# A change to a kernel

A Trainium2 kernel in Tile for eight cores. Each change is traced through the code before it is run; then its result is given, and at the end why.

## The inputs

From the reference program:

~~~python
D_MODEL = 1024
BATCH = 1
SEQ = 1024
DEPTH = 1
HEAD_DIM = 64
ATTN_HEADS_PER_GROUP = 8
DILATED_GROUPS = ((128, 1), (512, 4), (2048, 16))
N_GROUPS = 3
ATTN_WIDTH = ATTN_HEADS_PER_GROUP * HEAD_DIM
N_ATTN_HEADS = N_GROUPS * ATTN_HEADS_PER_GROUP
QBLOCK = 128
N_BUCKETS = 32
MAX_DISTANCE = 2048
RWKV_HEADS = 8
RWKV_HEAD_SIZE = 64
RWKV_WIDTH = RWKV_HEADS * RWKV_HEAD_SIZE
DECAY_LORA = 64
AAA_LORA = 64
GN_EPS = 64e-5
RMS_EPS = 1e-6
QKV_COLS = 3 * N_GROUPS * ATTN_WIDTH
OFF_ATTN_GATE = QKV_COLS
OFF_RWKV = OFF_ATTN_GATE + ATTN_WIDTH
RWKV_SHIFT_COLS = 3 * RWKV_WIDTH + DECAY_LORA + AAA_LORA
OFF_RWKV_GATE = OFF_RWKV + RWKV_SHIFT_COLS
OFF_MERGE = OFF_RWKV_GATE + RWKV_WIDTH
IN_COLS = OFF_MERGE + 2 * D_MODEL
kernel_name = "hybrid_dilated_attn_rwkv7_gated_merge"
_drawn_inputs = setup_float32
def setup_float32(seed: int = 0) -> dict:
    key = jax.random.key(0)
    ks = jax.random.split(key, 20)
    f32 = jnp.float32
    nrm = lambda k, shape: jax.random.normal(k, shape, f32)
    L = DEPTH
    return {
        "x": nrm(ks[0], (BATCH, SEQ, D_MODEL)),
        "pre_norm_gain": 1.0 + 0.05 * nrm(ks[1], (L, D_MODEL)),
        "w_in": nrm(ks[2], (L, D_MODEL, IN_COLS)) * D_MODEL ** -0.5,
        "rel_bias": 0.5 * nrm(ks[3], (N_BUCKETS, N_ATTN_HEADS)),
        "rwkv_shift_mix": jax.random.uniform(ks[4], (L, RWKV_SHIFT_COLS), f32),
        "rwkv_w0": jax.random.uniform(ks[5], (L, RWKV_WIDTH), f32, -6.0, 1.0),
        "rwkv_w_up": nrm(ks[6], (L, DECAY_LORA, RWKV_WIDTH)) * 0.5 * DECAY_LORA ** -0.5,
        "rwkv_a0": 0.5 * nrm(ks[7], (L, RWKV_WIDTH)),
        "rwkv_a_up": nrm(ks[8], (L, AAA_LORA, RWKV_WIDTH)) * 0.5 * AAA_LORA ** -0.5,
        "rwkv_k_k": 0.85 + 0.05 * nrm(ks[9], (L, RWKV_WIDTH)),
        "rwkv_k_a": 1.0 + 0.05 * nrm(ks[10], (L, RWKV_WIDTH)),
        "rwkv_r_k": 0.1 * nrm(ks[11], (L, RWKV_HEADS, RWKV_HEAD_SIZE)),
        "rwkv_ln_w": 1.0 + 0.05 * nrm(ks[12], (L, RWKV_WIDTH)),
        "rwkv_ln_b": 0.01 * nrm(ks[13], (L, RWKV_WIDTH)),
        "w_up_attn": nrm(ks[14], (L, ATTN_WIDTH, D_MODEL)) * ATTN_WIDTH ** -0.5,
        "w_up_rwkv": nrm(ks[15], (L, RWKV_WIDTH, D_MODEL)) * RWKV_WIDTH ** -0.5,
        "w_out": nrm(ks[16], (L, D_MODEL, D_MODEL)) * D_MODEL ** -0.5,
        "post_norm_gain": 1.0 + 0.05 * nrm(ks[17], (L, D_MODEL)),
    }
def setup_float32(seed=0):
    import zlib
    import numpy as np
    out = dict(_drawn_inputs(seed))
    spreads = {}
    factors = {'rwkv_w_up': 3.391, 'rwkv_ln_b': 8.0}
    for name, (base, spread) in spreads.items():
        noise = np.random.default_rng([zlib.crc32(name.encode()), seed]).standard_normal(out[name].shape)
        drawn = base * np.exp(spread * noise) if base else spread * noise
        out[name] = __import__('jax').numpy.asarray(drawn.astype(out[name].dtype))
    for name, factor in factors.items():
        out[name] = (out[name] * factor).astype(out[name].dtype)
    return out
def setup_inputs():
    return {k: jnp.asarray(v).astype(jnp.bfloat16) for k, v in setup_float32(0).items()}
~~~

## The kernel

This version passes the check below. Parts that the changes do not touch are left out, as marked.

~~~python
import math
from collections import deque
from contextlib import ExitStack
import ml_dtypes
import numpy as np
import concourse.bass as bass
from concourse import mybir
from concourse.kernels.custom_comms import mesh
from concourse.libnrt import PhysicalAddress, logical_to_physical_core_id
from concourse.replica_groups import get_dma_mask_from_physical
AF = mybir.ActivationFunctionType
ALU = mybir.AluOpType
AX = mybir.AxisListType
BF = mybir.dt.bfloat16
F32 = mybir.dt.float32
RG = [list(range(8))]
CORES = ("core_a", "core_b", "hbm")
T = 1024
QKV = 4608
OFF_GATE = 4608
OFF_RWKV = 5120
OFF_RGATE = 6784
OFF_MERGE = 7296
DIL = (1, 4, 16)
NEG = -1e30
# ... lines 26 to 40 left out
def _bucket(dist):
    d = np.maximum(np.asarray(dist), 0)
    ratio = np.log(np.maximum(d, 1).astype(np.float32) / 16) / np.float32(math.log(2048 / 16))
    large = np.minimum(16 + (ratio * 16).astype(np.int32), 31)
    return np.where(d < 16, d, large).astype(np.int32)
def _constants():
    eye = np.eye(128, dtype=np.float32)
# ... lines 48 to 50 left out
    mask_t = np.tile(np.concatenate([strict, incl], axis=1), (2, 1))
    mask_p = np.tile(strict.T, (2, 1))
    eye2 = np.tile(np.eye(64, dtype=np.float32), (2, 1))
    cen = np.tile(np.eye(64, dtype=np.float32) - 1.0 / 64, (2, 1))
# ... lines 55 to 81 left out
def kernel(tc, ins, outs):
    nc = tc.nc
    cst_np, hot_np = _constants()
    NCST = cst_np.shape[1]
# ... lines 86 to 88 left out
    vec_d = nc.dram_tensor("relvec", [1, 3 * 384], BF)
# ... lines 90 to 93 left out
    PS = bass.MemoryType.PSUM
    with tc.tile_pool(name="sb", bufs=1) as sb, tc.tile_pool(name="pr", bufs=4, space=PS) as pr_, tc.tile_pool(
        name="pp", bufs=2, space=PS
    ) as pp_, tc.tile_pool(name="pa", bufs=2, space=PS) as pa_:
        def st(shape, dt, name, tag=None):
            return sb.tile(shape, dt, name=name, tag=tag or name)
        def psum(pool, tag):
            def make(name, dt=F32):
                return pool.tile([128, 512 if dt == F32 else 1024], dt, name=name, tag=tag)
            return make
        prt, ppt, pat = psum(pr_, "pr"), psum(pp_, "pp"), psum(pa_, "pa")
        mm = nc.tensor.matmul
        pid = nc.sync.partition_id()
        def cols(off):
            return bass.ds(pid * 64 + off, 64)
        def c8(t):
            return t[:].rearrange("p (c t) -> p c t", c=8)
        I32 = mybir.dt.int32
        order = ExitStack()
        def rsqrt(dst, src, name):
            n = src.shape[1]
            half, sh, y, t = (st([128, n], d, name + s_) for d, s_ in ((F32, "h"), (I32, "i"), (F32, "y"), (F32, "t")))
            nc.vector.tensor_scalar(sh[:], src.bitcast(I32), 1, None, ALU.logical_shift_right)
            nc.vector.tensor_scalar(half[:], src, -0.5, None, ALU.mult)
            nc.vector.tensor_scalar(y[:].bitcast(I32), sh[:], -1, 0x5F3759DF, ALU.mult, ALU.add)
            for it in range(3):
                nc.vector.tensor_tensor(t[:], y[:], y[:], ALU.mult)
                nc.vector.tensor_tensor(t[:], t[:], half[:], ALU.mult)
                nc.vector.scalar_tensor_tensor(dst if it == 2 else y[:], t[:], 1.5, y[:], ALU.add, ALU.mult)
# ... lines 123 to 125 left out
        mhalf = st([128, 16], F32, "mhalf")
# ... lines 127 to 136 left out
        def take(n):
            o_[0] += n
            return cst[:, o_[0] - n : o_[0]]
        eye, flip, mask_t, mask_p, eye2, cen = (take(n) for n in (128, 128, 128, 64, 64, 64))
        sel1, exp1, sel2, exp2, mkm, selb = (take(n) for n in (64, 32, 8, 16, 384, 384))
        prm = st([10, 64], BF, "prm")
        NR = 10
# ... lines 144 to 173 left out
        lam = st([128, 8, 65], F32, "lam")
# ... lines 175 to 232 left out
        def hT(kt, half):
            return hq[kt // 2][:, 4 * half : 4 * half + 4, 128 * (kt % 2) : 128 * (kt % 2) + 128]
# ... lines 235 to 278 left out
        rkb = st([128, 64], BF, "rkb")
        nc.vector.tensor_copy(out=rkb[:], in_=pf[:, 4:5].to_broadcast([128, 64]))
        def P(j):
            return pf[:, j : j + 1]
        lo, hi = H = [slice(0, 64), slice(64, 128)]
        def each(fn, q=None):
            for c in range(8) if q is None else range(4 * q, 4 * q + 4):
                for hf in range(2):
                    fn(c, H[hf])
        def bc(ap, n, m=8):
            return ap.unsqueeze(1).to_broadcast([128, m, n])
        def c4(t):
            return t[:].rearrange("p (c t) -> p c t", c=4)
        def blk_(t, b):
            return t[:, 128 * b : 128 * b + 128]
        q01 = st([128, T], BF, "q01")
# ... lines 295 to 313 left out
        jobs = deque()
        def fill(n):
            for _ in range(min(n, len(jobs))):
                jobs.popleft()[1]()
        def upto(key):
            while any(k == key for k, _ in jobs):
                fill(1)
        def add(key, pool, name, steps, done):
            box = {}
            def run(n):
                if n == 0:
                    box["ps"] = pool(name)
                steps(n, box["ps"])
                if n == 7:
                    done(box["ps"])
            for n in range(8):
                jobs.append((key, lambda n=n: run(n)))
        def add_pair(j, a, b, pools=(ppt, ppt)):
            def make(half):
                def steps(kt, ps):
                    mm(ps[:], w_p[:, j, kt, :], hT(kt, half), start=kt == 0, stop=kt == 7)
                def done(ps):
                    evac(a[0], ps[lo, :], a[1], half, a[2])
                    evac(b[0], ps[hi, :], b[1], half, b[2])
                return steps, done
            for half in range(2):
                add(f"p{j}", pools[half], f"p_p{j}", *make(half))
        def add_fold(key, w, done):
            def steps(kt, ps):
                for half in range(2):
                    mm(ps[64 * half : 64 * half + 64, :], w(kt), hT(kt, half), start=kt == 0, stop=kt == 7)
            add(key, ppt, "p_" + key, steps, done)
        def add_gates(q):
            def steps(n, ps):
                d = n // 2
                for kt in range(4 * (n % 2), 4 * (n % 2) + 4):
                    mm(
                        blk_(ps, d),
                        w_m[q][:, kt, 128 * d : 128 * d + 128],
                        hown[:, kt, :],
                        start=kt == 0,
                        stop=kt == 7,
                    )
            def done(ps):
                nc.scalar.activation(tg[:, 4 * q : 4 * q + 4, :], c4(ps), AF.Tanh, scale=0.5)
            add(f"g{q}", ppt, "p_g", steps, done)
        zt = st([128, 512], BF, "zt", tag="sq")
        zs = st([128, 512], BF, "zs")
        zsh = st([128, 512], BF, "zsh", tag="fk")
        lz = st([128, 512], BF, "lz", tag="bb")
        def zr_done(ps):
            nc.scalar.activation(zt[:], ps[:], AF.Tanh, scale=0.5)
            nc.vector.scalar_tensor_tensor(zs[:], zt[:], 1.0, ps[:], ALU.add, ALU.mult)
            nc.gpsimd.tensor_scalar(zsh[:], zs[:], 0.5, None, ALU.mult)
            nc.gpsimd.tensor_scalar(lz[:], zs[:], P(20), None, ALU.mult)
        v0f = st([128, 512], BF, "v0f", tag="ta")
        def v0_done(ps):
            nc.scalar.activation(v0f[:], ps[:], AF.Copy)
        zas = st([64, T], BF, "zas")
        zat = st([128, 512], BF, "zat", tag="fk2")
        def za_done(ps):
            nc.scalar.activation(zat[:], ps[:], AF.Tanh, scale=0.5)
            for hf in range(2):
                nc.vector.scalar_tensor_tensor(
                    zas[:, 512 * hf : 512 * hf + 512], zat[H[hf], :], 1.0, ps[H[hf], :], ALU.add, ALU.mult
                )
        add_pair(0, (q01[lo], 0, 0.125), (q01[hi], 1, 0.125), (ppt, pat))
        add_pair(1, (k0z[lo], 0, None), (k1z[hi], 1, None))
        add_pair(2, (q2z[lo], 2, 0.125), (k2z[lo], 2, None))
        add_pair(3, (vp[lo], 1, None), (vp[hi], 2, None))
        add_fold("zr", lambda kt: w_f[:, kt, 3, :], zr_done)
        add_fold("v0", lambda kt: w_v0[:, kt, :], v0_done)
        add_gates(2)
        add_gates(3)
        add_fold("za", lambda kt: w_f[:, kt, 4, :], za_done)
        add_gates(0)
        add_gates(1)
        hk = st([128, 3, 2, 256], BF, "hk")
        pgb = st([128, 1024], BF, "pgb")
        def make_bias():
            rows = st([1, 3 * 384], BF, "rows1", tag="PT")
            for g in range(3):
                ps = pat("p_vec")
                mm(ps[0:1, 0:384], tab[:, 0:1], hot[:, 384 * g : 384 * g + 384], start=True, stop=True)
                nc.scalar.activation(rows[:, 384 * g : 384 * g + 384], ps[0:1, 0:384], AF.Copy)
            nc.sync.dma_start(out=vec_d[:, :], in_=rows[:])
            nc.vector.tensor_copy(out=hk[0:1, 0, 0, 0:1], in_=rk[0:1, 0:1])
            nc.vector.memset(hk[:, 0:2, 0, 0:128], NEG)
            hsrc = vec_d[0:1, 0:256].copy()
            src = bass.AP(tensor=hsrc.tensor, offset=hsrc.offset, ap=[[1, 128], [384, 3], [1, 256]])
            nc.sync.dma_start(out=hk[:, :, 1, :], in_=src)
            src = bass.AP(tensor=hsrc.tensor, offset=hsrc.offset + 128, ap=[[1, 128], [384, 2], [1, 128]])
            nc.sync.dma_start(out=hk[:, 0:2, 0, 128:256], in_=src)
            nc.sync.dma_start(out=hk[0:64, 2, 1, 0:64], in_=neg_d[:, :])
            for j in range(4):
                nc.sync.dma_start(
                    out=w_m[j][:],
                    in_=wv[:, :, OFF_MERGE + 512 * j : OFF_MERGE + 512 * j + 512],
                )
            for j, n in enumerate(("w_up_attn", "w_up_rwkv")):
                nc.sync.dma_start(out=w_u[:, j], in_=ins[n][0].rearrange("(k p) d -> p k d", p=128))
            nc.sync.dma_start(out=pgb[:], in_=ins["post_norm_gain"][0:1, :].to_broadcast([128, 1024]))
        order.enter_context(tc.manual_schedule(engines={mybir.EngineType.PE}))
        pk, pr, pv = ppt("p_k"), ppt("p_r"), pat("p_v")
        for k0 in (0, 2, 4, 6):
            for j, ps in ((1, pk), (0, pr), (2, pv)):
                for kt in range(k0, k0 + 2):
                    for half in range(2):
                        mm(ps[64 * half : 64 * half + 64, :], w_f[:, kt, j, :], hT(kt, half), start=kt == 0, stop=kt == 7)
        def mix_fold(ps, j, name):
            t = st([128, 512], BF, name)
            nc.scalar.activation(t[:], ps[:], AF.Copy, scale=P(11 + j))
            e = st([128, 1], F32, name + "e")
            nc.scalar.activation(e[64:128, :], ps[0:64, 511:512], AF.Copy, scale=pf[0:64, 5 + j : 6 + j])
            nc.vector.scalar_tensor_tensor(
                t[:, 1:512], ps[:, 0:511], P(5 + j), t[:, 1:512], ALU.mult, ALU.add
            )
            nc.vector.tensor_tensor(t[64:128, 0:1], t[64:128, 0:1], e[64:128, :], ALU.add)
            return t
# ... lines 433 to 436 left out
        nc.scalar.activation(low[0:64, :], low[0:64, :], AF.Tanh)
        psw, psa = prt("p_w"), prt("p_a")
        for r0, ps in ((0, psw), (64, psa)):
            for half in range(2):
                mm(
                    ps[64 * half : 64 * half + 64, :],
                    up2[r0 : r0 + 64, :],
                    low[r0 : r0 + 64, 512 * half : 512 * half + 512],
                    start=True,
                    stop=True,
                )
        fill(7)
        order.enter_context(tc.manual_schedule(engines={mybir.EngineType.PE, mybir.EngineType.DVE}))
        kx = mix_fold(pk, 1, "kx")
        thw = st([128, 512], F32, "thw")
        nc.scalar.activation(thw[:], psw[:], AF.Tanh, bias=P(15), scale=0.5)
        sq = st([128, 512], BF, "sq")
        nc.scalar.activation(sq[:], kx[:], AF.Square, scale=P(2))
        ta = st([128, 512], BF, "ta")
        nc.scalar.activation(ta[:], psa[:], AF.Tanh, bias=P(16), scale=0.5)
        pss = [prt("p_ss0"), prt("p_ss1")]
        for n in range(8):
            h0 = 64 * (n // 4)
            c0 = 128 * (n % 4)
            mm(pss[n // 4][:, n % 4 : n % 4 + 1], sq[h0 : h0 + 64, c0 : c0 + 128], ones[h0 : h0 + 64, 0:1], start=True, stop=True)
        fill(6)
        nc.vector.tensor_scalar(lam[:, :, 1:65], c8(thw), 1.0, None, ALU.add)
        Lp = st([128, 8, 65], F32, "Lp")
        nc.vector.tensor_tensor_scan(
            Lp[:].rearrange("p c t -> p (c t)"),
            smask[:].rearrange("p c t -> p (c t)"),
            lam[:].rearrange("p c t -> p (c t)"),
            0.0,
            ALU.mult,
            ALU.add,
        )
        e_in = st([128, 512], BF, "e_in")
        e_ex = st([128, 512], BF, "e_ex")
        e_ng = st([128, 512], BF, "e_ng")
        wc = st([128, 8], F32, "wc")
        nc.scalar.activation(c8(e_ng), Lp[:, :, 1:65], AF.Exp, scale=-C1)
        nc.scalar.activation(c8(e_ex), Lp[:, :, 0:64], AF.Exp, scale=C1)
        nc.scalar.activation(c8(e_in), Lp[:, :, 1:65], AF.Exp, scale=C1)
        nc.scalar.activation(wc[:], Lp[:, :, 64], AF.Exp, scale=C1)
        ssf = st([128, 8], F32, "ssf")
        for hf in range(2):
            nc.vector.tensor_scalar(ssf[:, 4 * hf : 4 * hf + 4], pss[hf][:, 0:4], 1e-24, None, ALU.max)
        rnf = st([128, 8], F32, "rnf")
        rsqrt(rnf[:], ssf[:], "rn")
        rnb = st([128, 8], BF, "rnb")
        nc.vector.tensor_copy(out=rnb[:], in_=rnf[:])
        psn = prt("p_rn")
        for n in range(8):
            h0 = 64 * (n // 4)
            c0 = 128 * (n % 4)
            mm(
                psn[h0 : h0 + 64, c0 : c0 + 128],
                rnb[:, n : n + 1].to_broadcast([128, 64]),
                eye,
                start=True,
                stop=True,
            )
        an = st([128, 512], BF, "an", tag="sq")
        ang = st([128, 512], BF, "ang", tag="bb")
        kn = st([128, 512], BF, "kn")
        bt = st([128, 8, 64], BF, "bt")
        ar = st([128, 8, 128], BF, "ar")
        nc.vector.tensor_scalar(an[:], ta[:], -0.5, -0.5, ALU.mult, ALU.add)
        nc.vector.tensor_tensor(ang[:], an[:], e_ng[:], ALU.mult)
        nc.vector.scalar_tensor_tensor(kn[:], kx[:], P(17), psn[:], ALU.mult, ALU.mult)
        nc.vector.tensor_tensor(bt[:], c8(kn), c8(ang), ALU.mult)
        ahead = nc.vector.tensor_tensor(ar[:, :, 0:64], c8(kn), c8(e_ex), ALU.mult)
        order.close()
        order.enter_context(tc.manual_schedule(engines={mybir.EngineType.PE}))
        nc.sync.dma_start(out=w_v0[:], in_=wv[:, :, cols(3072)])
        nc.sync.dma_start(out=w_f[:, :, 3, :], in_=wv[:, :, cols(OFF_RGATE)])
        nc.sync.dma_start(out=w_f[:, :, 4, :], in_=wv[:, :, cols(OFF_GATE)])
        with tc.issue_after(ahead.ins):
            rx = mix_fold(pr, 0, "rx")
            nc.vector.tensor_tensor(ar[:, :, 64:128], c8(rx), c8(e_in), ALU.mult)
            fk = st([128, 512], BF, "fk")
            nc.vector.tensor_scalar(fk[:], ta[:], P(18), P(19), ALU.mult, ALU.add)
            k2 = st([128, 512], BF, "k2")
            nc.vector.tensor_tensor(k2[:], kx[:], fk[:], ALU.mult)
            kt_ = st([128, 8, 64], BF, "kt_")
            nc.vector.tensor_tensor(kt_[:], c8(k2), c8(e_ng), ALU.mult)
            vx = mix_fold(pv, 2, "vx")
            rk = st([128, 512], BF, "rk")
            nc.vector.tensor_tensor(rk[:], rx[:], k2[:], ALU.mult)
        fill(5)
        Pn = st([128, 8, 64], BF, "Pn")
        ABb = st([128, 8, 128], BF, "ABb")
        ABk = st([128, 8, 128], BF, "ABk")
        Ws = [st([128, 8, 128], BF, f"W{n}", tag=f"W{n}") for n in range(2)]
        Ps = [Pn, st([128, 8, 64], BF, "Pc1")]
        TT = st([128, 8, 64], BF, "TT")
        bkT = st([128, 2, 8, 64], BF, "bkT")
        aR = st([128, 8, 128], BF, "aR")
        vT = st([128, 8, 64], BF, "vT")
        for q in range(2):
            s4 = slice(4 * q, 4 * q + 4)
            ps = c8(prt("p_P"))
            each(lambda c, h: mm(ps[h, c % 4, :], ar[h, c, 0:64], bt[h, c, :], start=True, stop=True), q)
            each(lambda c, h: mm(ps[h, 4 + c % 4, :], bt[h, c, :], ar[h, c, 0:64], start=True, stop=True), q)
            nc.vector.tensor_tensor(Pn[:, s4], ps[:, 0:4], bc(mask_p, 64, 4), ALU.mult)
            nc.vector.tensor_tensor(ABb[:, s4, 0:64], ps[:, 4:8], bc(mask_t[:, 0:64], 64, 4), ALU.mult)
        def side0():
            tok = prt("p_tok", BF)
            t = tok[:].rearrange("p (q c t) -> p q c t", q=2, c=8)
            each(lambda c, h: nc.tensor.transpose(t[h, 0, c, :], bt[h, c, :], eye[h, h]))
            each(lambda c, h: nc.tensor.transpose(t[h, 1, c, :], ar[h, c, 0:64], eye[h, h]))
            nc.scalar.activation(bkT[:, 0], t[:, 0], AF.Copy)
            nc.scalar.activation(aR[:, :, 0:64], t[:, 1], AF.Copy)
        def side1():
            ps = c8(prt("p_B"))
            each(lambda c, h: mm(ps[h, c, :], bt[h, c, :], ar[h, c, 64:128], start=True, stop=True))
            nc.vector.tensor_tensor(ABb[:, :, 64:128], ps, bc(mask_t[:, 64:128], 64), ALU.mult)
        def side2():
            for q in range(2):
                ps = c4(prt("p_K"))
                each(lambda c, h: mm(ps[h, c % 4, :], kt_[h, c, :], ar[h, c, :], start=True, stop=True), q)
                nc.vector.tensor_tensor(ABk[:, 4 * q : 4 * q + 4], ps, bc(mask_t, 128, 4), ALU.mult)
        def side3():
            tok = prt("p_tok", BF)
            t = tok[:].rearrange("p (q c t) -> p q c t", q=2, c=8)
            each(lambda c, h: nc.tensor.transpose(t[h, 0, c, :], kt_[h, c, :], eye[h, h]))
            nc.scalar.activation(bkT[:, 1], t[:, 0], AF.Copy)
            pv = prt("p_vc")
            each(lambda c, h: mm(c8(pv)[h, c, :], vx[h, 64 * c : 64 * c + 64], cen[h, :], start=True, stop=True))
            nc.scalar.activation(vT[:], c8(pv), AF.Copy)
        def side4():
            pR = prt("p_R")
            each(lambda c, h: mm(c8(pR)[h, c, :], ABk[h, c, 0:64], vT[h, c, :], start=True, stop=True))
            nc.scalar.activation(aR[:, :, 64:128], c8(pR), AF.Copy)
        sides = [side0, side1, side2, side3, side4, None]
        for lv in range(6):
            W, W2 = Ws[(lv + 1) % 2], Ws[lv % 2]
            Pc, Pc2 = Ps[lv % 2], Ps[(lv + 1) % 2]
            for q in range(2):
                s4 = slice(4 * q, 4 * q + 4)
                if lv == 0:
                    nc.vector.tensor_tensor(W2[:, s4, 64:128], ABb[:, s4, 0:64], bc(eye2, 64, 4), ALU.add)
                    pn = c8(prt("p_n"))
                    each(lambda c, h: mm(pn[h, c % 4, :], ABb[h, c, 0:64], Pc[h, c, :], start=True, stop=True), q)
                    each(lambda c, h: mm(pn[h, 4 + c % 4, :], Pc[h, c, :], ABb[h, c, 0:64], start=True, stop=True), q)
                    nc.vector.tensor_copy(out=Pc2[:, s4], in_=pn[:, 0:4])
                    nc.scalar.activation(W2[:, s4, 0:64], pn[:, 4:8], AF.Copy)
                elif lv < 5:
                    pw_, pq_ = c4(prt("p_W")), c8(prt("p_q"))
                    each(lambda c, h: mm(pw_[h, c % 4, :], Pc[h, c, :], W[h, c, :], start=True, stop=True), q)
                    each(lambda c, h: mm(pq_[h, c % 4, :], W[h, c, 0:64], Pc[h, c, :], start=True, stop=True), q)
                    if lv < 4:
                        nc.scalar.activation(W2[:, s4, 0:64], pw_[:, :, 0:64], AF.Copy)
                    nc.vector.tensor_tensor(W2[:, s4, 64:128], pw_[:, :, 64:128], W[:, s4, 64:128], ALU.add)
                    nc.scalar.activation(Pc2[:, s4], pq_[:, 0:4], AF.Copy)
                else:
                    pt_ = c8(prt("p_T"))
                    each(lambda c, h: mm(pt_[h, c % 4, :], Pc[h, c, :], W[h, c, 64:128], start=True, stop=True), q)
                    nc.vector.tensor_tensor(TT[:, s4], pt_[:, 0:4], W[:, s4, 64:128], ALU.add)
                if q == 0 and sides[lv]:
                    sides[lv]()
                if q == 1:
                    fill(3)
            if lv == 0:
                make_bias()
        GH = st([128, 8, 128], BF, "GH")
        for q in range(2):
            pG = c4(prt("p_G"))
            each(lambda c, h: mm(pG[h, c % 4, :], TT[h, c, :], aR[h, c, :], start=True, stop=True), q)
            if q == 0:
                nc.scalar.activation(GH[:, 0:4], pG, AF.Copy)
            else:
                nc.vector.tensor_copy(out=GH[:, 4:8], in_=pG)
        fill(3)
        MT = st([128, 8, 128], BF, "MT")
        dup = lambda ap: ap.unsqueeze(1).to_broadcast([64, 2, 64])
        for q in range(2):
            pM = c4(prt("p_M"))
            def trans(c, h):
                o = pM[h, c % 4, :].rearrange("p (d t) -> p d t", d=2)
                mm(o, GH[h, c, 0:64], dup(bkT[h, 0, c, :]), start=True, stop=False)
                mm(o, eye2[h, :], dup(eye2[h, :]), start=False, stop=True)
            each(trans, q)
            nc.scalar.activation(MT[:, 4 * q : 4 * q + 4, :], pM, AF.Copy)
        fill(1)
        pN, pQ = prt("p_N"), prt("p_Q")
        def trans2(c, h):
            mm(c8(pN)[h, c, :], bkT[h, 0, c, :], GH[h, c, 64:128], start=True, stop=False)
            mm(c8(pN)[h, c, :], bkT[h, 1, c, :], vT[h, c, :], start=False, stop=True)
        each(trans2)
        NW = st([128, 8, 64], F32, "NW", tag="Lp")
        nc.vector.tensor_tensor(NW[:], c8(pN), wc[:].unsqueeze(2).to_broadcast([128, 8, 64]), ALU.mult)
        each(lambda c, h: mm(c8(pQ)[h, c, :], GH[h, c, 0:64], ABb[h, c, 64:128], start=True, stop=True))
        upto("p2")
        qs = (q01, q01, q2z)
        ks = (k0z, k1z, k2z)
        mcb = st([128, 24], BF, "mcb")
        nmf = st([128, 24], F32, "nmf")
        pt = [st([128, 8, 256], BF, "pt0"), st([128, 8, 256], BF, "pt1"), st([128, 8, 128], BF, "pt2")]
        def scores(g, ck, pool):
            ps = pool("p_s")
            if g < 2:
                n, wd = 2, 256
                other = g == 0 and ck > 0
                bias = hk[:, 0, 1:2, :].to_broadcast([128, 2, 256]) if other else hk[:, g]
            else:
                n, wd = 4, 128
                bias = hk[:, 2, 1:2, 0:128].to_broadcast([128, 4, 128])
            p3 = ps[:].rearrange("p (e k) -> p e k", e=n)
            mm(p3, flip, bias, start=True, stop=False)
            first = []
            for e in range(n):
                blk = n * ck + e
                q = blk_(qs[g], blk)
                first.append(g == 2 or (blk == 0 if g == 0 else blk % 2 == 0))
                if not first[-1]:
                    mm(p3[:, e, 0:128], q, blk_(ks[g], blk - 1), start=False, stop=False)
                mm(p3[:, e, wd - 128 : wd], q, blk_(ks[g], blk), start=False, stop=e == n - 1)
            c0 = 8 * g + n * ck
            nc.vector.tensor_reduce(nmf[:, c0 : c0 + n], p3, AX.X, ALU.max, negate=True)
            for e in range(n):
                w0 = wd - 128 if first[e] else 0
                nc.scalar.activation(
                    pt[g][:, n * ck + e, w0:wd], p3[:, e, w0:wd], AF.Exp, bias=nmf[:, c0 + e : c0 + e + 1]
                )
        chunks = deque((g, ck) for g in range(3) for ck in range(4 if g < 2 else 2))
        pools = deque([pat, pat, prt, pat, pat, prt, pat, pat, prt, pat])
        Z = st([128, 16, 64], BF, "Z")
        nc.gpsimd.tensor_copy(out=Z[0:1, 0, 0:1], in_=rnf[0:1, 0:1])
        nc.gpsimd.memset(Z[:], 0.0)
        pZ = prt("p_Z")
        for n in range(15):
            c, h2 = n % 8, H[(n + 1) // 8]
            mm(c8(pZ)[:, c, :], MT[:, c, :], Z[:, n, :], start=True, stop=True)
            h = H[n // 8]
            nc.vector.scalar_tensor_tensor(
                Z[h2, n + 1, :], c8(pZ)[h, c, :], wc[h, c : c + 1], NW[h, c, :], ALU.mult, ALU.add
            )
            if chunks:
                scores(*chunks.popleft(), pools.popleft())
                fill(1)
            else:
                fill(2)
        one = st([128, 1], F32, "one")
        nc.vector.tensor_scalar(one[64:128, :], Z[64:128, 15, 0:1], 0.0, 1.0, ALU.mult, ALU.add)
        nc.vector.tensor_scalar(one[0:64, :], Z[0:64, 7, 0:1], 0.0, 1.0, ALU.mult, ALU.add)
        QT = st([128, 8, 64], BF, "QT", tag="Pn")
        nc.vector.scalar_tensor_tensor(QT[:], c8(pQ), one[:], ar[:, :, 64:128], ALU.mult, ALU.add)
        nc.vector.tensor_scalar(mcb[:], nmf[:], -1.0, None, ALU.mult)
        l1 = st([128, 8, 8], BF, "l1")
        nc.vector.tensor_tensor(
            l1[:], mcb[:, 8:16].unsqueeze(2).to_broadcast([128, 8, 8]), sel1.rearrange("p (b n) -> p b n", b=8), ALU.mult
        )
        l2 = st([128, 8, 8], BF, "l2")
        nc.vector.tensor_tensor(l2[:], mcb[:, 16:24].unsqueeze(2).to_broadcast([128, 8, 8]), bc(sel2, 8), ALU.mult)
        pm = pat("p_m")
        pm3 = pm[0:8, 0:384].rearrange("p (g t) -> p g t", g=3)
        mm(pm3[:, 0, :], mcb[:, 0:8], eye, start=True, stop=False)
        for r in range(4):
            for b in range(2):
                mm(
                    pm3[:, 1, :].rearrange("p (c r) -> p r c", r=4)[:, r, :],
                    l1[:, 2 * r + b, :],
                    exp1,
                    start=False,
                    stop=False,
                )
        for j in range(8):
# ... lines 705 to 716 left out
        for n in range(3):
            mm(pw3[:, n, :], selb[0:8, 128 * n : 128 * n + 128], m8[:], start=True, stop=True)
        mm(pw[:, 384:392], m8[:], eye[0:8, 0:8], start=True, stop=True)
        mkv = st([128, 3, 128], BF, "mkv")
        nc.vector.tensor_tensor(mkv[:], pw3, mkm.rearrange("p (n t) -> p n t", n=3), ALU.mult)
        ma = st([128, 24], F32, "ma")
        nc.vector.tensor_copy(out=ma[:, 0:8], in_=pw[:, 384:392])
        nc.vector.tensor_reduce(
            ma[:, 8:16].rearrange("p (r b) -> p r b", r=4),
            mkv[:, 0:2].rearrange("p b (c r) -> p r b c", r=4),
            AX.X,
            ALU.add,
        )
        nc.vector.tensor_reduce(ma[:, 16:24], mkv[:, 2].rearrange("p (c j e) -> p j c e", c=8, j=8), AX.XY, ALU.add)
        wd_ = st([128, 24], F32, "wd_")
        nc.vector.tensor_tensor(wd_[:], nmf[:], ma[:], ALU.add)
        wg = st([128, 24], F32, "wg")
        nc.scalar.activation(wg[:], wd_[:], AF.Exp, scale=-1.0)
        diag = st([128, 24, 128], BF, "diag")
        for n in range(24):
            if n % 5 in (1, 3):
                nc.scalar.activation(diag[:, n, :], eye, AF.Copy, scale=wg[:, n : n + 1])
            else:
                nc.vector.tensor_scalar(diag[:, n, :], eye, wg[:, n : n + 1], None, ALU.mult)
        upto("zr")
        pY = prt("p_Y")
        y3 = c8(pY)
        def yout(c, h):
            mm(y3[h, c, :], QT[h, c, :], Z[h, c + (8 if h.start else 0), :], start=True, stop=False)
            mm(y3[h, c, :], ABb[h, c, 64:128], GH[h, c, 64:128], start=False, stop=False)
            mm(y3[h, c, :], ABk[h, c, 64:128], vT[h, c, :], start=False, stop=True)
        each(yout)
        ysq = st([128, 8, 64], F32, "ysq", tag="lam")
        var, var2, rsd = (st([128, 8], F32, n) for n in ("var", "var2", "rsd"))
        yn = st([128, 8, 64], BF, "yn", tag="e_ng")
        og = st([128, 512], BF, "og", tag="e_ex")
        nc.scalar.activation(ysq[:], y3, AF.Square)
        nc.vector.tensor_reduce(var[:], ysq[:], AX.X, ALU.add)
        nc.vector.tensor_scalar(var2[:], var[:], 1.0 / 64, 64e-5, ALU.mult, ALU.add)
        rsqrt(rsd[:], var2[:], "rs")
        nc.vector.tensor_tensor(yn[:], y3, rsd[:].unsqueeze(2).to_broadcast([128, 8, 64]), ALU.mult)
        fill(4)
        pS = prt("p_S")
        for h in H:
            mm(pS[h, :], rkb[h, :], rk[h, :], start=True, stop=True)
        bz = st([128, 512], BF, "bz", tag="e_in")
        nc.vector.tensor_tensor(bz[:], vx[:], pS[:], ALU.mult)
        nc.vector.scalar_tensor_tensor(bz[:], bz[:], P(9), zsh[:], ALU.add, ALU.mult)
        us = []
        def exchange(j, sd):
            nm = "ra"[j]
            rc = st([128, 8, 128], BF, "recv_" + nm, tag="ABb" if j == 0 else "ABk")
            mesh.tile_mesh_alltoall_device(tc, rc[0:64], sd[:].rearrange("p (s f) -> p s f", s=8), replica_groups=RG)
            v4 = rc[:].rearrange("p (k e) t -> p k e t", e=2)
            nc.vector.tensor_copy(out=v4[64:128, :, 0, :], in_=v4[0:64, :, 1, :])
            u = st([128, 8, 128], BF, "u_" + nm, tag=f"W{j}")
            us.append((u, v4))
        def finish(j):
            u, v4 = us[j]
            nm = "ra"[j]
            for hf in range(2):
                ps = ppt("p_y" + nm)
                for d in range(4):
                    dt = 4 * hf + d
                    for k in range(4):
                        mm(blk_(ps, d), w_u[:, 1 - j, k, 128 * dt : 128 * dt + 128], v4[:, k, 0, :], start=k == 0, stop=k == 3)
                d4 = slice(4 * hf, 4 * hf + 4)
                t0 = 8 * (1 - j) + 4 * hf
                nc.vector.scalar_tensor_tensor(u[:, d4], tg[:, t0 : t0 + 4], 1.0, c4(ps), ALU.add, ALU.mult)
                if j == 1:
                    nc.vector.tensor_tensor(u[:, d4], u[:, d4], us[0][0][:, d4], ALU.add)
        items = []
        for g in range(3):
            for kb in range(8):
                two = (kb < 7) if g == 0 else (g == 1 and kb % 2 == 0)
                items += [(g, kb, kb + n) for n in range(2 if two else 1)]
        PT = st([128, 35, 128], BF, "PT")
        def weighted(i0):
            ps = (prt if (i0 // 4) % 2 else pat)("p_pt")
            part = items[i0 : i0 + 4]
            for n, (g, kb, qb) in enumerate(part):
                if g == 2:
                    lhs = pt[2][:, qb, :]
                else:
                    lhs = pt[g][:, qb, 128:256] if qb == kb else pt[g][:, qb, 0:128]
                mm(blk_(ps, n), lhs, diag[:, 8 * g + qb, :], start=True, stop=True)
            n = len(part)
            dst, src_ = PT[:, i0 : i0 + n, :], c4(ps)[:, 0:n]
            if (i0 // 4) % 2:
                nc.scalar.activation(dst, src_, AF.Copy)
            else:
                nc.vector.tensor_copy(out=dst, in_=src_)
        weighted(0)
        fill(2)
        weighted(4)
        fill(2)
        send = st([64, T], BF, "send")
        pO = prt("p_O", BF)
        each(lambda c, h: nc.tensor.transpose(pO[h, 64 * c : 64 * c + 64], yn[h, c, :], eye[h, h]))
        nc.vector.tensor_tensor(og[:], pO[:, 0:512], lz[:], ALU.mult)
        for hf in range(2):
            nc.vector.tensor_tensor(send[:, 512 * hf : 512 * hf + 512], og[H[hf], :], bz[H[hf], :], ALU.add)
        exchange(0, send)
        for i0 in range(8, 35, 4):
            weighted(i0)
            fill(1)
        upto("p3")
        upto("v0")
        t0, t12 = pat("p_vt", BF), pat("p_vt", BF)
        for b in range(4):
            nc.tensor.transpose(blk_(t0, b), blk_(v0f, b), eye)
        for b in range(8):
            nc.tensor.transpose(blk_(t12, b), blk_(vp, b), eye)
        t0 = t0[:, 0:512].rearrange("p (b f t) -> p f b t", b=4, f=2)
        t12 = t12[:].rearrange("p (b f t) -> p f b t", b=8, f=2)
        nc.scalar.activation(vaug[0][:, :, 0:64].rearrange("p (f b) t -> p f b t", f=2), t0, AF.Copy)
        nc.scalar.activation(vaug[1][:, :, 0:64], t12[:, 0], AF.Copy)
        nc.vector.tensor_copy(out=vaug[2][:, :, 0:64], in_=t12[:, 1])
        upto("za")
        upto("g3")
        w_o = []
        for n, t_ in enumerate(("w_m2", "w_m3")):
            w_o.append(st([128, 4, 1024], BF, f"w_o{n}", tag=t_))
            nc.sync.dma_start(
                out=w_o[n][:], in_=ins["w_out"][0].rearrange("(k p) d -> p k d", p=128)[:, 4 * n : 4 * n + 4, :]
            )
        pv = [prt("p_o0"), prt("p_o1")]
        todo = [[], []]
        for n, (g, kb, qb) in enumerate(items):
            lhs = vaug[g][:, kb, :]
            if g == 0:
                todo[qb // 4].append((blk_(pv[qb // 4], qb % 4), lhs, PT[:, n, :]))
            elif g == 1:
                o = pv[qb % 2][:].rearrange("p (i r) -> p r i", r=4)[:, qb // 2, :]
# ... lines 851 to 944 left out
~~~

## The check

Each version is built for the chip and then run in the instruction-level simulator with its race detector on. The run must end, and the outputs must be finite and agree with the reference within bounds. A version can fail by a data race, a semaphore race, a deadlock, NaN or inf, wrong values, a read of memory that it has not written, or a refusal by the build. The simulator fills memory that was never written with NaN and refuses most reads of bytes that still belong to an earlier tile. Tile gives a tile its slot at its first write; tiles of one tag take their slots in the order in which the code first writes them, while other ready work may be reordered; a deadlock over slots is found when the kernel is built.

## Change 1, to the kernel above

~~~diff
--- before.py
+++ after.py
@@ -445,7 +445,7 @@
                     start=True,
                     stop=True,
                 )
-        fill(7)
+        fill(4)
         order.enter_context(tc.manual_schedule(engines={mybir.EngineType.PE, mybir.EngineType.DVE}))
         kx = mix_fold(pk, 1, "kx")
         thw = st([128, 512], F32, "thw")
@@ -459,7 +459,7 @@
             h0 = 64 * (n // 4)
             c0 = 128 * (n % 4)
             mm(pss[n // 4][:, n % 4 : n % 4 + 1], sq[h0 : h0 + 64, c0 : c0 + 128], ones[h0 : h0 + 64, 0:1], start=True, stop=True)
-        fill(6)
+        fill(9)
         nc.vector.tensor_scalar(lam[:, :, 1:65], c8(thw), 1.0, None, ALU.add)
         Lp = st([128, 8, 65], F32, "Lp")
         nc.vector.tensor_tensor_scan(
@@ -505,24 +505,10 @@
         nc.vector.tensor_tensor(ang[:], an[:], e_ng[:], ALU.mult)
         nc.vector.scalar_tensor_tensor(kn[:], kx[:], P(17), psn[:], ALU.mult, ALU.mult)
         nc.vector.tensor_tensor(bt[:], c8(kn), c8(ang), ALU.mult)
-        ahead = nc.vector.tensor_tensor(ar[:, :, 0:64], c8(kn), c8(e_ex), ALU.mult)
-        order.close()
-        order.enter_context(tc.manual_schedule(engines={mybir.EngineType.PE}))
+        nc.vector.tensor_tensor(ar[:, :, 0:64], c8(kn), c8(e_ex), ALU.mult)
         nc.sync.dma_start(out=w_v0[:], in_=wv[:, :, cols(3072)])
         nc.sync.dma_start(out=w_f[:, :, 3, :], in_=wv[:, :, cols(OFF_RGATE)])
         nc.sync.dma_start(out=w_f[:, :, 4, :], in_=wv[:, :, cols(OFF_GATE)])
-        with tc.issue_after(ahead.ins):
-            rx = mix_fold(pr, 0, "rx")
-            nc.vector.tensor_tensor(ar[:, :, 64:128], c8(rx), c8(e_in), ALU.mult)
-            fk = st([128, 512], BF, "fk")
-            nc.vector.tensor_scalar(fk[:], ta[:], P(18), P(19), ALU.mult, ALU.add)
-            k2 = st([128, 512], BF, "k2")
-            nc.vector.tensor_tensor(k2[:], kx[:], fk[:], ALU.mult)
-            kt_ = st([128, 8, 64], BF, "kt_")
-            nc.vector.tensor_tensor(kt_[:], c8(k2), c8(e_ng), ALU.mult)
-            vx = mix_fold(pv, 2, "vx")
-            rk = st([128, 512], BF, "rk")
-            nc.vector.tensor_tensor(rk[:], rx[:], k2[:], ALU.mult)
         fill(5)
         Pn = st([128, 8, 64], BF, "Pn")
         ABb = st([128, 8, 128], BF, "ABb")
@@ -547,24 +533,34 @@
             each(lambda c, h: nc.tensor.transpose(t[h, 1, c, :], ar[h, c, 0:64], eye[h, h]))
             nc.scalar.activation(bkT[:, 0], t[:, 0], AF.Copy)
             nc.scalar.activation(aR[:, :, 0:64], t[:, 1], AF.Copy)
+        fk, k2, rk = (st([128, 512], BF, n) for n in ("fk", "k2", "rk"))
+        kt_ = st([128, 8, 64], BF, "kt_")
+        mixed = {}
         def side1():
+            rx = mixed["r"] = mix_fold(pr, 0, "rx")
+            nc.vector.tensor_tensor(ar[:, :, 64:128], c8(rx), c8(e_in), ALU.mult)
             ps = c8(prt("p_B"))
             each(lambda c, h: mm(ps[h, c, :], bt[h, c, :], ar[h, c, 64:128], start=True, stop=True))
             nc.vector.tensor_tensor(ABb[:, :, 64:128], ps, bc(mask_t[:, 64:128], 64), ALU.mult)
         def side2():
+            nc.vector.tensor_scalar(fk[:], ta[:], P(18), P(19), ALU.mult, ALU.add)
+            nc.vector.tensor_tensor(k2[:], kx[:], fk[:], ALU.mult)
+            nc.vector.tensor_tensor(kt_[:], c8(k2), c8(e_ng), ALU.mult)
             for q in range(2):
                 ps = c4(prt("p_K"))
                 each(lambda c, h: mm(ps[h, c % 4, :], kt_[h, c, :], ar[h, c, :], start=True, stop=True), q)
                 nc.vector.tensor_tensor(ABk[:, 4 * q : 4 * q + 4], ps, bc(mask_t, 128, 4), ALU.mult)
         def side3():
+            vx = mixed["v"] = mix_fold(pv, 2, "vx")
             tok = prt("p_tok", BF)
             t = tok[:].rearrange("p (q c t) -> p q c t", q=2, c=8)
             each(lambda c, h: nc.tensor.transpose(t[h, 0, c, :], kt_[h, c, :], eye[h, h]))
             nc.scalar.activation(bkT[:, 1], t[:, 0], AF.Copy)
-            pv = prt("p_vc")
-            each(lambda c, h: mm(c8(pv)[h, c, :], vx[h, 64 * c : 64 * c + 64], cen[h, :], start=True, stop=True))
-            nc.scalar.activation(vT[:], c8(pv), AF.Copy)
+            pvc = prt("p_vc")
+            each(lambda c, h: mm(c8(pvc)[h, c, :], vx[h, 64 * c : 64 * c + 64], cen[h, :], start=True, stop=True))
+            nc.scalar.activation(vT[:], c8(pvc), AF.Copy)
         def side4():
+            nc.vector.tensor_tensor(rk[:], mixed["r"][:], k2[:], ALU.mult)
             pR = prt("p_R")
             each(lambda c, h: mm(c8(pR)[h, c, :], ABk[h, c, 0:64], vT[h, c, :], start=True, stop=True))
             nc.scalar.activation(aR[:, :, 64:128], c8(pR), AF.Copy)
@@ -596,7 +592,7 @@
                 if q == 0 and sides[lv]:
                     sides[lv]()
                 if q == 1:
-                    fill(3)
+                    fill(2)
             if lv == 0:
                 make_bias()
         GH = st([128, 8, 128], BF, "GH")
@@ -627,6 +623,8 @@
         NW = st([128, 8, 64], F32, "NW", tag="Lp")
         nc.vector.tensor_tensor(NW[:], c8(pN), wc[:].unsqueeze(2).to_broadcast([128, 8, 64]), ALU.mult)
         each(lambda c, h: mm(c8(pQ)[h, c, :], GH[h, c, 0:64], ABb[h, c, 64:128], start=True, stop=True))
+        QT = st([128, 8, 64], BF, "QT", tag="Pn")
+        nc.vector.tensor_tensor(QT[:], c8(pQ), ar[:, :, 64:128], ALU.add)
         upto("p2")
         qs = (q01, q01, q2z)
         ks = (k0z, k1z, k2z)
@@ -677,11 +675,18 @@
                 fill(1)
             else:
                 fill(2)
-        one = st([128, 1], F32, "one")
-        nc.vector.tensor_scalar(one[64:128, :], Z[64:128, 15, 0:1], 0.0, 1.0, ALU.mult, ALU.add)
-        nc.vector.tensor_scalar(one[0:64, :], Z[0:64, 7, 0:1], 0.0, 1.0, ALU.mult, ALU.add)
-        QT = st([128, 8, 64], BF, "QT", tag="Pn")
-        nc.vector.scalar_tensor_tensor(QT[:], c8(pQ), one[:], ar[:, :, 64:128], ALU.mult, ALU.add)
+        pY = prt("p_Y")
+        y3 = c8(pY)
+        def yout(c, h):
+            mm(y3[h, c, :], QT[h, c, :], Z[h, c + (8 if h.start else 0), :], start=True, stop=False)
+            mm(y3[h, c, :], ABb[h, c, 64:128], GH[h, c, 64:128], start=False, stop=False)
+            mm(y3[h, c, :], ABk[h, c, 64:128], vT[h, c, :], start=False, stop=True)
+        each(yout)
+        ysq = st([128, 8, 64], F32, "ysq", tag="lam")
+        var, var2, rsd = (st([128, 8], F32, n) for n in ("var", "var2", "rsd"))
+        yn = st([128, 8, 64], BF, "yn", tag="e_ng")
+        og = st([128, 512], BF, "og", tag="e_ex")
+        nc.scalar.activation(ysq[:], y3, AF.Square)
         nc.vector.tensor_scalar(mcb[:], nmf[:], -1.0, None, ALU.mult)
         l1 = st([128, 8, 8], BF, "l1")
         nc.vector.tensor_tensor(
@@ -738,30 +743,6 @@
                 nc.scalar.activation(diag[:, n, :], eye, AF.Copy, scale=wg[:, n : n + 1])
             else:
                 nc.vector.tensor_scalar(diag[:, n, :], eye, wg[:, n : n + 1], None, ALU.mult)
-        upto("zr")
-        pY = prt("p_Y")
-        y3 = c8(pY)
-        def yout(c, h):
-            mm(y3[h, c, :], QT[h, c, :], Z[h, c + (8 if h.start else 0), :], start=True, stop=False)
-            mm(y3[h, c, :], ABb[h, c, 64:128], GH[h, c, 64:128], start=False, stop=False)
-            mm(y3[h, c, :], ABk[h, c, 64:128], vT[h, c, :], start=False, stop=True)
-        each(yout)
-        ysq = st([128, 8, 64], F32, "ysq", tag="lam")
-        var, var2, rsd = (st([128, 8], F32, n) for n in ("var", "var2", "rsd"))
-        yn = st([128, 8, 64], BF, "yn", tag="e_ng")
-        og = st([128, 512], BF, "og", tag="e_ex")
-        nc.scalar.activation(ysq[:], y3, AF.Square)
-        nc.vector.tensor_reduce(var[:], ysq[:], AX.X, ALU.add)
-        nc.vector.tensor_scalar(var2[:], var[:], 1.0 / 64, 64e-5, ALU.mult, ALU.add)
-        rsqrt(rsd[:], var2[:], "rs")
-        nc.vector.tensor_tensor(yn[:], y3, rsd[:].unsqueeze(2).to_broadcast([128, 8, 64]), ALU.mult)
-        fill(4)
-        pS = prt("p_S")
-        for h in H:
-            mm(pS[h, :], rkb[h, :], rk[h, :], start=True, stop=True)
-        bz = st([128, 512], BF, "bz", tag="e_in")
-        nc.vector.tensor_tensor(bz[:], vx[:], pS[:], ALU.mult)
-        nc.vector.scalar_tensor_tensor(bz[:], bz[:], P(9), zsh[:], ALU.add, ALU.mult)
         us = []
         def exchange(j, sd):
             nm = "ra"[j]
@@ -806,10 +787,24 @@
                 nc.scalar.activation(dst, src_, AF.Copy)
             else:
                 nc.vector.tensor_copy(out=dst, in_=src_)
+        upto("zr")
+        pS = prt("p_S")
+        for h in H:
+            mm(pS[h, :], rkb[h, :], rk[h, :], start=True, stop=True)
+        bz = st([128, 512], BF, "bz", tag="e_in")
+        nc.vector.tensor_tensor(bz[:], mixed["v"][:], pS[:], ALU.mult)
+        nc.vector.scalar_tensor_tensor(bz[:], bz[:], P(9), zsh[:], ALU.add, ALU.mult)
+        nc.vector.tensor_reduce(var[:], ysq[:], AX.X, ALU.add)
+        nc.vector.tensor_scalar(var2[:], var[:], 1.0 / 64, 64e-5, ALU.mult, ALU.add)
+        nc.gpsimd.tensor_tensor(rsd[:], var2[:], mhalf[:, 0:8], ALU.pow)
         weighted(0)
         fill(2)
         weighted(4)
         fill(2)
+        for i0 in range(8, 35, 4):
+            weighted(i0)
+            fill(1)
+        nc.vector.tensor_tensor(yn[:], y3, rsd[:].unsqueeze(2).to_broadcast([128, 8, 64]), ALU.mult)
         send = st([64, T], BF, "send")
         pO = prt("p_O", BF)
         each(lambda c, h: nc.tensor.transpose(pO[h, 64 * c : 64 * c + 64], yn[h, c, :], eye[h, h]))
@@ -817,9 +812,6 @@
         for hf in range(2):
             nc.vector.tensor_tensor(send[:, 512 * hf : 512 * hf + 512], og[H[hf], :], bz[H[hf], :], ALU.add)
         exchange(0, send)
-        for i0 in range(8, 35, 4):
-            weighted(i0)
-            fill(1)
         upto("p3")
         upto("v0")
         t0, t12 = pat("p_vt", BF), pat("p_vt", BF)
~~~

### Trace

1. The diff in order.
   - `fill(7)` becomes `fill(4)`; `fill(6)` becomes `fill(9)`. These move PE job steps on tag `pp`.
   - `ahead`, `order.close()`, the PE-only re-entry and the `issue_after` block go. The PE+DVE manual schedule therefore stays in force, and `rx`, `fk`, `k2`, `kt_`, `vx`, `rk` are no longer produced there.
   - `fk`, `k2`, `rk`, `kt_` are created after `side0`. Their writes move to `side1` (`rx`, `ar[:, :, 64:128]`), `side2` (`fk`, `k2`, `kt_`), `side3` (`vx`) and `side4` (`rk`). `pv` inside `side3` becomes `pvc`.
   - `fill(3)` in the level loop becomes `fill(2)`.
   - `QT` moves before the score loop and loses the `one` factor.
   - `pY`, `yout`, `ysq` move to just after the Z loop.
   - `upto("zr")`, `pS`, `bz` and the variance move to just before `weighted(0)`. `rsd` comes from a GpSimd `pow` with `mhalf`.
   - The remaining `weighted` calls move before `yn`, `send` and `exchange(0, send)`.

2. Job counts. `add_pair(0, ...)` gives 16 steps, 0 to 7 in `ppt` and 8 to 15 in `pat`. `fill(4)` runs steps 0 to 3, `fill(9)` runs 4 to 12, `fill(5)` runs 13 to 17, and each level adds two: level 0 runs 18 and 19, level 5 runs 28 and 29.
   Does the longer hold of `pr` starve the two `pp` slots? `pk` and `pr` hold both at first. Step 0 needs `pk` freed, which `kx = mix_fold(pk, 1, "kx")` does, and `kx` needs only matmuls issued earlier plus its own scalars. Step 16 (p1, first half) takes the slot freed by p0's first half while `pr` still holds the other. Step 24 is the next `pp` allocation; it falls at level 3, after `side1` at level 1 has read `pr`. No cycle there.

3. Tag `pa`, two slots. `pv` holds one until `side3` at level 3. Steps 8 to 15 use the other, and step 15 falls in `fill(5)`. `make_bias` then takes `pat("p_vec")` three times at the end of level 0, and each is read by ScalarE right after its matmul, so one slot serves all three in turn. Scores come later, when `pv` is free.

4. Moved values and their consumers. `ar[:, :, 64:128]` is now written in `side1`, ahead of its first matmul read there. `kt_` is written in `side2` ahead of its first matmul. `vx` is written in `side3` ahead of the `cen` matmul. `mixed["r"]` is set at level 1 and read in `side4`; `mixed["v"]` is set at level 3 and read for `bz`. In `side3` the rename to `pvc` matters: a local assignment to `pv` would have made `mix_fold(pv, 2, "vx")` read an unbound local. With the rename, the outer `pv` is found.

5. `rk` deserves a search over the printed code for every use. Readers:
   - in the tail, `mm(pS[h, :], rkb[h, :], rk[h, :], ...)`;
   - in `make_bias`, `nc.vector.tensor_copy(out=hk[0:1, 0, 0, 0:1], in_=rk[0:1, 0:1])`.

   Writer: only `nc.vector.tensor_tensor(rk[:], mixed["r"][:], k2[:], ALU.mult)` in `side4`. Before the change the writer stood ahead of `fill(5)`, so both reads followed it.

6. Who writes `rk[0:1, 0:1]` before `make_bias` reads it? The level loop by hand:
   - lv = 0: q = 0 runs `side0`, q = 1 runs `fill(2)`, then `if lv == 0: make_bias()` runs. The copy reads `rk`.
   - lv = 1, 2, 3: `side1`, `side2`, `side3`. `k2`, an input of the `rk` product, is first written at lv = 2.
   - lv = 4, q = 0: `side4` writes `rk` for the first time.

   So the read is traced four levels ahead of the only write. `rk` has its own tag by the default `tag or name`, so no earlier tile's data reaches it under that name. The name itself resolves, because the generator assignment `fk, k2, rk = ...` precedes the loop; the tile exists as an object without a written byte or a slot.

7. Could scheduling rescue it? Dependencies follow the traced order, so a later write is not a producer for an earlier read; at most the write must wait for the read. VectorE is also under manual order here, since the scope entered before `kx` is not closed, and that puts the copy ahead of `side4`'s multiply. Does it matter that the copied value is discarded, since `nc.vector.memset(hk[:, 0:2, 0, 0:128], NEG)` covers the same element? The value never reaches an output, which argues against NaN there, but the access itself is still a read of bytes that nothing wrote. The step stands as a fault.

8. Other places, briefly. `QT` shares tag `Pn`; the last reader of `Pn` is level 4, where `Pc = Ps[0]`, and level 5 uses `Ps[1]`, so the reuse is ordered. Dropping `one` leaves `pQ + ar`, since `one` was Z times 0.0 plus 1.0, which is 1 for finite Z.
   `zsh` has tag `fk`: zr steps are jobs 64 to 71, while `upto("p2")` stops at 48, so `fk` in `side2` comes first. `bz` reuses `e_in` after `side1`, `yn` reuses `e_ng` after `side2`, and `og` reuses `e_ex`; all come later in the code.

9. `pr` slots in the tail: `pY` holds one of four through `diag` and the weighted chunks until `yn`. `pS` is read by `bz`, and odd chunks take `prt` one at a time and are copied out by ScalarE. Three slots suffice on the printed lines; lines 705 to 716 are left out. The Trainium skill's PSUM page says GpSimd cannot touch PSUM; the `pow` reads `var2` and `mhalf` and writes `rsd`, all SBUF tiles, so that rule is met. The fill of `mhalf` is among the omitted lines. `yout` reads Z slots 0 to 15, all written by the loop or the memset.

10. Weighing. Tags, slots and PSUM holds close on the printed lines, and the arithmetic rewrites agree. The one fault is certain on every schedule: `make_bias`, an unedited function called at level 0, still reads `rk[0:1, 0:1]`, whose only writer moved to `side4` at level 4. The forecast is a refused or flagged read of memory never written. A complaint while building, or a stall over a tile without a slot, is a lesser possibility for the same cause.

Verdict before the run: it reads memory that it has not written, or goes out of bounds (chance of passing: 4 in 100).

### Result

The version read memory that it had not written, or went out of bounds.

~~~text
concourse.bass_interp.WorkerFailure: Worker process crashed during simulation: 1 (exit code 1), 2 (exit code 1), 3 (exit code 1), 4 (exit code 1), 5 (exit code 1), 6 (exit code 1), 7 (exit code 1), 8 (exit code 1)
Worker 1 raised RuntimeError: Attempt to read data for sbuf tensor rk_529 (id: 100) accessed memory that's uninitialized
(The other workers' errors are in this exception's `raised`, and on stderr.)
~~~

## Trying a fix

Step 6 found it: `rk_529`, reported by worker 1, is the `rk` that `make_bias` reads at level 0. A repair can give that discarded copy a BF source already written; `kn` is, before the level loop, while `rk` stays in `side4`. The other printed `rk` read follows `side4`.

~~~diff
--- before.py
+++ after.py
@@ -398,5 +398,5 @@
                 nc.scalar.activation(rows[:, 384 * g : 384 * g + 384], ps[0:1, 0:384], AF.Copy)
             nc.sync.dma_start(out=vec_d[:, :], in_=rows[:])
-            nc.vector.tensor_copy(out=hk[0:1, 0, 0, 0:1], in_=rk[0:1, 0:1])
+            nc.vector.tensor_copy(out=hk[0:1, 0, 0, 0:1], in_=kn[0:1, 0:1])
             nc.vector.memset(hk[:, 0:2, 0, 0:128], NEG)
             hsrc = vec_d[0:1, 0:256].copy()
~~~

`kn` is fully written on VectorE before `bt` and `ar`, so the level 0 copy reads defined bytes, and the memset still follows it. The patch adds no tile, PSUM slot or space. Faults that the early stop hid remain possible: the fill of `mhalf`, the `pow`, or VectorE's longer manual order in the left-out tail. The printed slot order closes, so a pass is more likely than not. Chance of passing: 84 in 100.

The patched version passed the check.

The pass confirms that the read in `make_bias` was the fault and that the rest of change 1 meets the check; the patched version was not run on a chip. The patch cures it: the copy now has a written source. It gives up the copy's link to `rk`, but no part of the change. Deleting the copy would be another mend, since the traced order already places the memset.

## Why change 1 failed

The deciding rule is the check's own: a `tensor_copy` that reads bytes that nothing has written fails, even if the value is overwritten afterwards. In the passing kernel the product was written in the `issue_after` block, ahead of the level loop, and that order protected the read.

On a chip (not run) the copy would fetch stale bytes into one element that the following memset replaces, both on VectorE; the Trainium skill says ScalarE/VectorE/GpSimdE queues are strict FIFO, and Tile orders overlapping writes. By the code no output depends on the value, so only the checker objects.

The trace in hindsight. The forecast was right, by the right cause. Steps 5 and 6 decided it: a search for every use of `rk`, then the level loop run by hand to lv = 4.

Recounted: 4 + 9 + 5 gives jobs 0 to 17, level 0 runs 18 and 19, level 5 runs 28 and 29; the zr steps are jobs 64 to 71. These agree.

The first result settled the doubt in step 10: the build finished and the simulator refused the read. A deadlock over slots is found when the kernel is built, so the finished build bears out the slot closings of steps 2, 3, 8 and 9. The failing run did not test the values of the tail. The patched version changes only the source of the copy, so its pass bears out the rest of change 1 within the check's bounds, the left-out lines behind step 9 included: the fill of `mhalf` and lines 705 to 716.

To carry over. When a tile's only writer moves later, search for every reader of that name, including reads in functions defined above it and left out of the diff, and compare the place of each read in the run, its loop trip included, with that of the write.
